# Two-layer encoder with windowed attention, gated convolution branch and gated feed-forward

A Trainium2 kernel in Tile, and a series of changes to it. Each change is traced through the code, then its result is given.

Each of the `DEPTH` = 2 layers normalises the rows, projects keys, values and queries, runs windowed attention interleaved with a convolution branch, merges the two through sigmoid gates, and ends with a gated feed-forward block. TensorE multiplies F32R operands that are split into a high and a low part, and the sigmoid-gate columns of `w_in` and the matrices `w_gate` and `w_up` are multiplied by a seven-product block scheme in `Pair`, driven by `run_pairs` over a list that `orders` builds. Most weights arrive by DMA in `raw` tiles (three slots) and are split into `hl` tiles (eight slots) by ScalarE with VectorE or an accumulating DMA. Sums live in eight PSUM banks, and operands and activations in 22 `u4` slots. Semaphores and slots are assigned automatically, so the order in which the code first writes the tiles of a tag decides who gets a slot next.

## The inputs

The reference program's inputs, by name, type and shape:

~~~text
x: float32 [1, 512, 1024]
g_pre_mix: float32 [2, 1024]
w_in: float32 [2, 1024, 6656]
attn_sink: float32 [2, 16]
conv_w: float32 [2, 3, 1024]
w_attn_proj: float32 [2, 1024, 1024]
w_conv_proj: float32 [2, 1024, 1024]
w_out: float32 [2, 1024, 1024]
g_post_mix: float32 [2, 1024]
g_pre_ffn: float32 [2, 1024]
w_gate: float32 [2, 1024, 2816]
w_up: float32 [2, 1024, 2816]
w_down: float32 [2, 2816, 1024]
g_post_ffn: float32 [2, 1024]
~~~

## The kernel

This version passes the check below.

~~~python
from contextlib import ExitStack
import numpy as np
import concourse.bass as bass
import concourse.tile as tile
from concourse import mybir
from concourse.masks import make_identity
from concourse._compat import with_exitstack
F32 = mybir.dt.float32
F32R = mybir.dt.float32r
BF16 = mybir.dt.bfloat16
AF = mybir.ActivationFunctionType
ALU = mybir.AluOpType
P = 128
D = 1024
T = 512
KT = D // P
NT = T // P
DEPTH = 2
HEADS = 16
HD = 64
KV = 4
GROUP = HEADS // KV
ROT = HD // 4
DFF = 2816
FT = DFF // P
EPS = 1e-6
AHEAD = 5
FAR = 8
LEAD = 12
NEG = -1e30
THETA = 500000.0
Q0, K0, V0 = 0, 1024, 1280
CB0, CC0, CX0 = 1536, 2560, 3584
GA0, GB0 = 4608, 5632
def shape_constants():
    pos = np.arange(T, dtype=np.float32)
    inv = np.power(
        np.float32(THETA), -np.arange(0, ROT, 2, dtype=np.float32) / np.float32(ROT)
    ).astype(np.float32)
    ang = (pos[:, None] * inv[None, :]).astype(np.float32).astype(np.float64)
    cos, sin = np.cos(ang).T, np.sin(ang).T
    half = ROT // 2
    c = np.ones((P, T), np.float32)
    s = np.zeros((P, T), np.float32)
    for h in range(P // HD):
        c[h * HD : h * HD + half] = cos
        c[h * HD + half : h * HD + ROT] = cos
        s[h * HD : h * HD + half] = -sin
        s[h * HD + half : h * HD + ROT] = sin
    q, k = np.arange(P)[:, None], np.arange(P)[None, :]
    mask = np.zeros((P, 3 * P), np.float32)
    mask[:, :P][k < q] = NEG
    mask[:, 2 * P :][k > q] = NEG
    return np.concatenate([c, s, mask], axis=1)
SWAP = [(i + ROT // 2) % ROT if i < ROT else i for i in range(32)]
@with_exitstack
def encoder(ctx: ExitStack, tc: tile.TileContext, a, out):
    nc = tc.nc
    cp = ctx.enter_context(tc.tile_pool(name="cp", bufs=1))
    wp = ctx.enter_context(tc.tile_pool(name="wp", bufs=1))
    up = ctx.enter_context(tc.tile_pool(name="up", bufs=1))
    sp = ctx.enter_context(tc.tile_pool(name="sp", bufs=1))
    pp = ctx.enter_context(tc.tile_pool(name="pp", bufs=8, space=bass.MemoryType.PSUM))
    E = mybir.EngineType
    def in_order(*engines):
        return tc.manual_schedule(engines=set(engines))
    names = {}
    def nm(s):
        names[s] = names.get(s, -1) + 1
        return f"{s}_{names[s]}"
    def bank():
        return pp.tile([P, 512], F32, tag="bank", name=nm("bank"))
    def unit(shape, dtype=F32R):
        return up.tile(shape, dtype, tag="u4", bufs=22, name=nm("u4"))
    def t4(shape, dtype=F32):
        return sp.tile(shape, dtype, tag="t4", bufs=6, name=nm("t4"))
    def t2(shape, dtype=F32):
        return sp.tile(shape, dtype, tag="t2", bufs=6, name=nm("t2"))
    def small(n, s="sm"):
        return sp.tile([P, n], F32, tag=s, bufs=4, name=nm(s))
    ident = cp.tile([P, P], F32, name="ident")
    make_identity(nc, ident)
    half = cp.tile([P, 1], F32, name="half")
    nc.vector.memset(half, -0.5)
    tab = cp.tile([P, 2 * T + 3 * P], F32, name="tab")
    cos, sin, mask = tab[:, :T], tab[:, T : 2 * T], tab[:, 2 * T :]
    sink = cp.tile([P, DEPTH * HEADS], F32, name="sink")
    cw = cp.tile([P, DEPTH, 3, KT], F32, name="cw")
    cw_rows = sp.tile([DEPTH * 3 * KT, P], F32, tag="t2", bufs=6, name="cw_rows")
    def load_constants():
        nc.sync.dma_start(tab, a["tab"])
        nc.sync.dma_start(sink, a["attn_sink"].rearrange("l h -> (l h)").partition_broadcast(P))
        nc.sync.dma_start(cw_rows, a["conv_w"].rearrange("l j (c p) -> (l j c) p", p=P))
    def taps():
        pt = bank()
        rows = DEPTH * 3 * KT
        nc.tensor.transpose(pt[:, :rows], cw_rows, ident[:rows, :rows])
        nc.vector.tensor_copy(cw.rearrange("p l j c -> p (l j c)"), pt[:, :rows])
    ycd = [tc.dram_tile([P, KT, T], F32, name=f"ycd{i}") for i in range(DEPTH)]
    xd = [tc.dram_tile([T, D], F32, name=f"xd{i}") for i in range(2 * DEPTH - 1)]
    def split_w(raw, h, lo, eng=nc.vector):
        nc.scalar.copy(h, raw)
        eng.tensor_tensor(out=lo, in0=raw, in1=h.bitcast(F32), op=ALU.subtract)
    def split_by_dma(h, lo, src):
        nc.scalar.copy(h, src)
        nc.scalar.activation(lo, src, AF.Copy, scale=-1.0)
        nc.gpsimd.dma_start(out=lo.bitcast(F32), in_=src, accum_op=ALU.add)
    def raw_tile():
        return wp.tile([P, 1024], F32, tag="raw", bufs=3, name=nm("raw"))
    def load_cols(w, c0, n, k0=0):
        raw = raw_tile()
        k = 1024 // n
        nc.sync.dma_start(
            raw.rearrange("p (k c) -> p k c", k=k),
            w[k0 * P : (k0 + k) * P, c0 : c0 + n].rearrange("(k p) c -> p k c", p=P),
        )
        return raw
    def hl_tile():
        return wp.tile([P, 2, 512], F32R, tag="hl", bufs=8, name=nm("hl"))
    def split_cols(raw, n):
        tiles = []
        for hf in range(2):
            hl = hl_tile()
            split_w(raw[:, hf * 512 : hf * 512 + 512], hl[:, 0], hl[:, 1])
            tiles.append(hl.rearrange("p a (k c) -> p a k c", c=n))
        per = 512 // n
        return lambda part, k: tiles[k // per][:, part, k % per]
    def w_cols(w, c0):
        return split_cols(load_cols(w, c0, P), P)
    def w_rows(w, k, resident):
        raw = raw_tile()
        nc.sync.dma_start(raw, w[k * P : (k + 1) * P, :])
        halves = []
        for hf in range(2):
            hl = unit([P, 2, 512]) if resident else hl_tile()
            split_w(raw[:, hf * 512 : hf * 512 + 512], hl[:, 0], hl[:, 1])
            halves.append(hl)
        return halves
    def mm3(acc, wh, wl, xh, xl, first, last, goes_on=False):
        nc.tensor.matmul(acc, wh, xl, start=first, stop=False, skip_group_check=goes_on)
        nc.tensor.matmul(acc, wl, xh, start=False, stop=False, skip_group_check=goes_on)
        nc.tensor.matmul(acc, wh, xh, start=False, stop=last, skip_group_check=goes_on)
    def gemm_steps(w, c0, xs):
        hl = w_cols(w, c0)
        acc = bank()
        for k in range(KT):
            mm3(acc, hl(0, k), hl(1, k), xs(k, 0), xs(k, 1), k == 0, k == KT - 1)
            yield
        return acc
    def run(steps):
        while True:
            try:
                next(steps)
            except StopIteration as e:
                return e.value
    def gemm(w, c0, xs):
        return run(gemm_steps(w, c0, xs))
    def gemm_half(accs, hls, xs, h):
        ts = slice(h * 256, h * 256 + 256)
        for acc, hl in zip(accs, hls):
            for k in range(KT):
                mm3(acc[:, ts], hl(0, k), hl(1, k), xs(k, 0)[:, ts], xs(k, 1)[:, ts], k == 0, k == KT - 1)
    def split_to(h, lo, src):
        nc.scalar.copy(h, src)
        nc.vector.tensor_tensor(out=lo, in0=src, in1=h.bitcast(F32), op=ALU.subtract)
    def g_tile(g):
        t = t4([P, D])
        nc.sync.dma_start(t, g.partition_broadcast(P))
        return t
    def rstd(ss):
        v = small(1, "v")
        nc.vector.tensor_scalar(v, ss, EPS, None, op0=ALU.add)
        return inv_sqrt(v)
    def inv_sqrt(v):
        r = small(1, "r")
        nc.gpsimd.tensor_tensor(out=r, in0=v, in1=half, op=ALU.pow)
        return r
    def square_sum(src, n):
        junk = t2([P, n], BF16)
        s = small(1, "ss")
        nc.scalar.activation(junk, src, AF.Square, scale=1.0 / 32.0, accum_out=s)
        return s
    def scale_rows(x, r, g):
        nc.vector.scalar_tensor_tensor(x, x, r, g, op0=ALU.mult, op1=ALU.mult)
    def pre_norm(x, g, xs):
        r = rstd(square_sum(x, D))
        nc.vector.scalar_tensor_tensor(xs, x, r, g, op0=ALU.mult, op1=ALU.mult)
    def turn(t, xs, hT):
        ts = slice(t * P, (t + 1) * P)
        for hf in range(2):
            pt = bank()
            for j in range(4):
                nc.tensor.transpose(
                    pt[:, j * P : (j + 1) * P], xs[:, (4 * hf + j) * P : (4 * hf + j + 1) * P], ident
                )
            ks = slice(4 * hf, 4 * hf + 4)
            split_to(hT[:, 0, ks, ts], hT[:, 1, ks, ts], pt.rearrange("p (k c) -> p k c", k=4))
    def post_norm(accs, x, g, f, store=None):
        cs = [slice(hf * 512, hf * 512 + 512) for hf in range(2)]
        with in_order(E.DVE):
            ss = square_sum(accs[0], 512)
            v0, v = small(1, "v"), small(1, "v")
            nc.vector.tensor_scalar(v0, ss, EPS, None, op0=ALU.add)
            nc.vector.tensor_tensor(out=f[:, cs[0]], in0=accs[0], in1=g[:, cs[0]], op=ALU.mult)
            ss = square_sum(accs[1], 512)
            nc.vector.tensor_tensor(out=v, in0=ss, in1=v0, op=ALU.add)
            r = inv_sqrt(v)
            nc.vector.tensor_tensor(out=f[:, cs[1]], in0=accs[1], in1=g[:, cs[1]], op=ALU.mult)
            for c in cs[::-1] if store else [slice(0, D)]:
                nc.vector.scalar_tensor_tensor(x[:, c], f[:, c], r, x[:, c], op0=ALU.mult, op1=ALU.add)
                if store:
                    store(c)
    def down(w, n, keep, act, after, turned, ahead=lambda: None):
        accs = [[bank() for _ in range(2)] for _ in range(NT)]
        def step(t, k, hf, hl, ak):
            ts = slice(t * P, (t + 1) * P)
            mm3(accs[t][hf], ak[0][:, ts], ak[1][:, ts], hl[:, 0], hl[:, 1], k == 0, k == n - 1)
        for k in range(n - keep):
            halves, ak = w_rows(w, k, False), act(k)
            for t in range(NT):
                for hf in range(2):
                    step(t, k, hf, halves[hf], ak)
        kept = [(act(k), w_rows(w, k, True)) for k in range(n - keep, n)]
        ahead()
        for t in range(NT):
            for hf in range(2):
                for i, (ak, halves) in enumerate(kept):
                    step(t, n - keep + i, hf, halves[hf], ak)
                if hf == 0 and t > 1:
                    turned(t - 2)
            after(t, accs[t])
    def h_tile():
        return up.tile([P, 2, KT, T], F32R, tag="h", bufs=1, name=nm("h"))
    def xs_of(hT):
        return lambda k, part: hT[:, part, k, :]
    TH = T // 2
    KH = KT // 2
    def row_of(op, k):
        n = KH // len(op)
        return op[k // n][:, :, k % n]
    def put_parts(op, src, split, cs=slice(0, TH)):
        n = KH // len(op)
        for i, x in enumerate(op):
            split(x[:, 0, :, cs], x[:, 1, :, cs], src[:, i * n : i * n + n])
    class Mixed:
        def __init__(self, hT):
            self.part = {
                (i, j): tuple(hT[:, part, i * KH : i * KH + KH, j * TH : j * TH + TH] for part in range(2))
                for i in range(2) for j in range(2)
            }
            whole = lambda i, j: [hT[:, :, i * KH : i * KH + KH, j * TH : j * TH + TH]]
            self.ops = {1: whole(0, 0), 2: whole(1, 0), 3: whole(1, 1), 7: whole(0, 1)}
        def op(self, p):
            return self.ops[p]
        def sums(self):
            def whole(i, j):
                h, lo = (x.bitcast(F32) for x in self.part[i, j])
                x = t4([P, KH, TH])
                nc.vector.tensor_tensor(out=x, in0=h, in1=lo, op=ALU.add)
                return x
            def put(p, x):
                if p not in self.ops:
                    self.ops[p] = [unit([P, 2, KH // 2, TH]) for _ in range(2)]
                put_parts(self.ops[p], x, split_to)
            x12 = whole(0, 1)
            x11 = whole(0, 0)
            nc.vector.tensor_tensor(out=x11, in0=x11, in1=x12, op=ALU.subtract)
            put(5, x11)
            x22 = whole(1, 1)
            nc.vector.tensor_tensor(out=x12, in0=x22, in1=x12, op=ALU.subtract)
            nc.vector.scalar_tensor_tensor(x22, x22, -1.0, x11, op0=ALU.mult, op1=ALU.subtract)
            put(6, x22)
            put(7, x12)
            x21 = whole(1, 0)
            nc.vector.scalar_tensor_tensor(x21, x22, -1.0, x21, op0=ALU.mult, op1=ALU.subtract)
            put(4, x21)
    class Rights:
        def __init__(self):
            self.h = up.tile([P, 4, 2, KH, TH], F32R, tag="h", bufs=1, name=nm("h"))
            self.ops = {p: [self.h[:, i]] for i, p in enumerate((1, 2, 3, 5))}
            self.x = {}
        def op(self, p):
            if p not in self.ops:
                self.ops[p] = [unit([P, 2, KH // 2, TH]) for _ in range(2)]
            return self.ops[p]
        def full(self, name):
            if name not in self.x:
                self.x[name] = unit([P, KH, TH], F32)
            return self.x[name]
        def turn(self, t, xs):
            cs = slice(t % 2 * P, t % 2 * P + P)
            pts = []
            for hf in range(2):
                pt = bank()
                for j in range(4):
                    nc.tensor.transpose(
                        pt[:, j * P : (j + 1) * P], xs[:, (4 * hf + j) * P : (4 * hf + j + 1) * P], ident
                    )
                pts.append(pt.rearrange("p (k c) -> p k c", k=KH))
            if t < 2:
                for p, name, pt in ((1, "11", pts[0]), (2, "21", pts[1])):
                    x = self.full(name)[:, :, cs]
                    nc.scalar.copy(x, pt)
                    self.put(p, x, cs)
                return
            x11, x22, x12 = (self.full(n)[:, :, cs] for n in ("11", "22", "12"))
            nc.vector.tensor_tensor(out=x11, in0=x11, in1=pts[0], op=ALU.subtract)
            self.put(5, x11, cs)
            nc.scalar.copy(x22, pts[1])
            nc.vector.tensor_tensor(out=x12, in0=x22, in1=pts[0], op=ALU.subtract)
        def put(self, p, src, cs):
            put_parts(self.op(p), src, split_by_dma if p in (7, 4) else split_to, cs)
        def sums(self, t):
            cs = slice(t % 2 * P, t % 2 * P + P)
            x11, x21, x22, x12 = (self.full(n)[:, :, cs] for n in ("11", "21", "22", "12"))
            self.put(3, x22, cs)
            nc.vector.scalar_tensor_tensor(x22, x22, -1.0, x11, op0=ALU.mult, op1=ALU.subtract)
            self.put(6, x22, cs)
            self.put(7, x12, cs)
            nc.vector.scalar_tensor_tensor(x21, x22, -1.0, x21, op0=ALU.mult, op1=ALU.subtract)
            self.put(4, x21, cs)
    class Pair:
        wide = False
        tiles = 1
        by_dma = ()
        def __init__(self, r, w0, c0, w1, c1):
            self.r, self.at = r, ((w0, c0), (w1, c1))
            self.raw, self.hl, self.done, self.halves = [None, None], {}, set(), 0
        def load(self, n, raw):
            self.raw[n] = raw
            w, c = self.at[n]
            nc.sync.dma_start(
                raw.rearrange("p (k c) -> p k c", k=KT), w[:, c : c + P].rearrange("(k p) c -> p k c", p=P)
            )
        def need(self, p):
            if self.raw[0] is None:
                self.load(0, raw_tile())
            if self.raw[1] is None and p not in (2, 1):
                self.load(1, unit([P, 1024], F32))
        def prep(self, p):
            if p in self.done:
                return
            if p == 3:
                self.prep(6)
            if p == 7:
                self.prep(3)
            self.done.add(p)
            self.need(p)
            l11, l12 = self.raw[0][:, :512], self.raw[0][:, 512:]
            if p not in (2, 1):
                l21, l22 = self.raw[1][:, :512], self.raw[1][:, 512:]
            if p == 5:
                self.sums = [t2([P, 512]) for _ in range(2)]
            add = lambda out, x, y: nc.vector.tensor_tensor(out=out, in0=x, in1=y, op=ALU.add)
            if p == 2:
                src = l12
            elif p == 1:
                src = l11
            elif p == 4:
                src = l22
            elif p == 5:
                src = self.sums[0]
                add(src, l21, l22)
            elif p == 6:
                src = self.sums[1]
                add(src, self.sums[0], l11)
            elif p == 3:
                src = self.sums[0]
                add(src, self.sums[1], l12)
            else:
                src = self.sums[1]
                add(src, l11, l21)
            hl = hl_tile()
            if p in self.by_dma:
                split_by_dma(hl[:, 0], hl[:, 1], src)
            else:
                split_w(src, hl[:, 0], hl[:, 1])
            self.hl[p] = hl.rearrange("p a (k c) -> p a k c", c=P)
        def product(self, p):
            if p == 2:
                self.ab = bank()
                self.b = self.ab if self.wide else self.ab[:, TH:]
            elif p == 1:
                self.a = bank() if self.wide else self.ab[:, :TH]
                self.v = t4([P, 4, TH])
                self.out0, self.out1 = (self.v[:, i : i + 2].rearrange("p a t -> p (a t)") for i in (2, 0))
            elif p == 5:
                self.c = bank() if self.wide else bank()[:, :TH]
            acc = self.b if p == 2 else self.c if p in (5, 3) else self.a
            hl, op, new = self.hl.pop(p), self.r.op(p), p in (2, 1, 5)
            wide = acc.shape[-1] == T
            if wide:
                for k in range(KH):
                    nc.tensor.matmul(
                        acc.rearrange("p (a t) -> p a t", a=2), hl[:, 0, k], row_of(op, k),
                        start=new and k == 0, stop=False, skip_group_check=True,
                    )
            for k in range(KH):
                x = row_of(op, k)
                if wide:
                    nc.tensor.matmul(
                        acc[:, :TH], hl[:, 1, k], x[:, 0], start=False, stop=k == KH - 1, skip_group_check=True
                    )
                else:
                    mm3(acc, hl[:, 0, k], hl[:, 1, k], x[:, 0], x[:, 1], new and k == 0, k == KH - 1, not new)
            if p == 2:
                return
            v0, v1, v2, v3 = (self.v[:, i] for i in range(4))
            if p == 1:
                self.total(v0, self.a)
                self.plus(v2, v0, self.b)
            elif p == 5:
                self.total(v1, self.c)
            elif p in (6, 3):
                if p == 6:
                    self.total(v0, self.a)
                self.halves += 1
                if self.halves == 2:
                    self.plus(v3, v0, self.c)
                    self.first()
            elif p == 7:
                if wide:
                    nc.vector.tensor_tensor(out=v1, in0=acc[:, TH:], in1=v1, op=ALU.add)
                nc.vector.scalar_tensor_tensor(v1, acc[:, :TH], -1.0, v1, op0=ALU.mult, op1=ALU.subtract)
            elif p == 4:
                if wide:
                    self.total(v0, acc)
                    self.a = v0
                self.second()
        def total(self, v, acc):
            if acc.shape[-1] == T:
                nc.scalar.copy(v, acc[:, TH:])
                nc.vector.tensor_tensor(out=v, in0=acc[:, :TH], in1=v, op=ALU.add)
            else:
                nc.scalar.copy(v, acc)
        def plus(self, out, x, acc):
            nc.vector.tensor_tensor(out=out, in0=acc[:, :TH], in1=x, op=ALU.add)
            if acc.shape[-1] == T:
                nc.vector.tensor_tensor(out=out, in0=acc[:, TH:], in1=out, op=ALU.add)
        def first(self):
            pass
        def second(self):
            pass
    EARLY = 5
    READY = 3
    SOON = 2
    def orders(n, early, lag):
        after = {1: 2, 6: 1, 7: 6, 4: 7, 3: 5}
        seq, at, opened = [], {}, 0
        def free(i, p):
            before = after.get(p)
            if before is None:
                return True
            if (i, before) not in at:
                return False
            return p == 1 or len(seq) - at[i, before] >= lag
        for i in range(early):
            seq += [(i, 2), (i, 1)]
            at[i, 2], at[i, 1] = len(seq) - 2, len(seq) - 1
        for i, p in ((0, 5), (1, 5)) if early < 3 else ((0, 5), (1, 5), (2, 5), (0, 3), (1, 3)):
            at[i, p] = len(seq)
            seq.append((i, p))
        opened = early
        while len(seq) < 7 * n:
            left = [i for i in range(opened) if (i, 4) not in at]
            pick = next(
                ((i, p) for i in left for p in (5, 6, 3, 7, 4) if (i, p) not in at and free(i, p) and (p != 4 or (i, 3) in at)), None
            )
            if opened < n and (len(left) < (2 if opened == n - 1 else 2) or pick is None):
                for p in (2, 1):
                    at[opened, p] = len(seq)
                    seq.append((opened, p))
                opened += 1
                continue
            if pick is None:
                pick = next((i, p) for i in left for p in (5, 6, 3, 7, 4) if (i, p) not in at)
            at[pick] = len(seq)
            seq.append(pick)
        return seq
    def run_pairs(pairs, seq, before=lambda n: None):
        for n, (i, p) in enumerate(seq):
            before(n)
            for j, q in seq[n : n + 2 * AHEAD]:
                pairs[j].need(q)
            for far in (True, False):
                left = FAR if far else AHEAD
                for j, q in seq[n : n + FAR]:
                    left -= pairs[j].tiles
                    if left < 0:
                        break
                    if not far or q in pairs[j].by_dma:
                        pairs[j].prep(q)
            pairs[i].product(p)
    hT = h_tile()
    g = t4([P, D])
    normed = [t4([P, D]) for _ in range(NT)]
    xsrc = a["x"]
    seq = orders(FT, EARLY, 3)
    merge_seq = []
    for n, item in enumerate(orders(KT, 2, 3)):
        tiles = range(5) if n == 0 else [5 + (n - 20) // 12] if n >= 20 and (n - 20) % 12 == 0 else []
        merge_seq += [(KT + m, 0) for m in tiles if m < KT] + [item]
    for l in range(DEPTH):
        w_in = a["w_in"][l]
        xs = xs_of(hT)
        def rope(acc):
            r1, r2 = t2([P, T]), t2([P, T])
            nc.vector.stream_shuffle(r2, acc, SWAP)
            nc.vector.tensor_tensor(out=r1, in0=acc, in1=cos, op=ALU.mult)
            nc.vector.tensor_tensor(out=r2, in0=r2, in1=sin, op=ALU.mult)
            nc.vector.tensor_tensor(out=r1, in0=r1, in1=r2, op=ALU.add)
            return r1
        lo_p, hi_p = slice(0, HD), slice(HD, P)
        kk = []
        def key_tile(acc):
            kr = rope(acc)
            for own, other in ((lo_p, hi_p), (hi_p, lo_p)):
                u = unit([P, 2, T])
                nc.scalar.copy(u[own, 0], kr[own])
                nc.scalar.copy(u[other, 0], kr[own])
                for to in (own, other):
                    nc.vector.tensor_tensor(out=u[to, 1], in0=kr[own], in1=u[own, 0].bitcast(F32), op=ALU.subtract)
                kk.append(u)
        vv = [unit([P, 2, KV, 2, HD]) for _ in range(2)]
        va = [None] * NT
        def value_product(t, ks=range(KT)):
            if ks[0] == 0:
                va[t] = bank()[:, : KV * HD]
            ts = slice(t * P, (t + 1) * P)
            for k in ks:
                h = hv[k // 4]
                mm3(va[t], xs(k, 0)[:, ts], xs(k, 1)[:, ts], h(0, k % 4), h(1, k % 4), k == 0, k == KT - 1)
        def value_split(t):
            dst = vv[t // 2][:, t % 2]
            split_to(dst[:, :, 0], dst[:, :, 1], va[t].rearrange("p (g d) -> p g d", g=KV))
        def value_tile(t):
            value_product(t)
            value_split(t)
        if l == 0:
            with in_order(E.PE, E.Activation, E.DVE, E.Pool, E.SP):
                idle = bank()
                def warm(n):
                    for _ in range(n):
                        nc.tensor.transpose(idle[:, :P], ident, ident)
                warm(30)
                raws = []
                for t in range(NT):
                    nc.sync.dma_start(normed[t], a["x"][t * P : (t + 1) * P, :])
                    if t == 0:
                        nc.sync.dma_start(g, a["g_pre_mix"][0].partition_broadcast(P))
                    if t < 3:
                        raws.append(load_cols(w_in, *((V0, KV * HD, t * KT // 2) if t < 2 else (K0, P))))
                r0 = rstd(square_sum(normed[0], D))
                for c in (slice(0, 512), slice(512, D)):
                    scale_rows(normed[0][:, c], r0, g[:, c])
                hv = [split_cols(raws[0], KV * HD)]
                turn(0, normed[0], hT)
                warm(8)
                r1 = rstd(square_sum(normed[1], D))
                raws.append(load_cols(w_in, K0 + P, P))
                load_constants()
                scale_rows(normed[1], r1, g)
                hv.append(split_cols(raws[1], KV * HD))
                value_product(0, range(KT // 2))
                r2 = rstd(square_sum(normed[2], D))
                turn(1, normed[1], hT)
                value_product(0, range(KT // 2, KT))
                scale_rows(normed[2], r2, g)
                hk = [split_cols(raws[2], P)]
                value_product(1)
                value_split(0)
                scale_rows(normed[3], rstd(square_sum(normed[3], D)), g)
                hk.append(split_cols(raws[3], P))
                ka = [bank(), bank()]
                gemm_half(ka[:1], hk[:1], xs, 0)
                turn(2, normed[2], hT)
                value_split(1)
                gemm_half(ka[1:], hk[1:], xs, 0)
                turn(3, normed[3], hT)
                value_product(2)
                value_product(3)
                value_split(2)
                value_split(3)
            taps()
        else:
            hv = [split_cols(load_cols(w_in, V0, KV * HD, i * KT // 2), KV * HD) for i in range(2)]
            hk = [w_cols(w_in, K0 + i * P) for i in range(2)]
            value_tile(0)
            value_tile(1)
            turn(2, normed[2], hT)
            ka = [bank(), bank()]
            gemm_half(ka[:1], hk[:1], xs, 0)
            value_tile(2)
            turn(3, normed[3], hT)
            gemm_half(ka[1:], hk[1:], xs, 0)
            value_tile(3)
        gemm_half(ka, hk, xs, 1)
        for acc in ka:
            key_tile(acc)
        qs = [None] * KT
        def query_tile(n):
            acc = yield from gemm_steps(w_in, Q0 + n * P, xs)
            qr = rope(acc)
            u = unit([P, 2, T])
            for i, (own, other) in enumerate(((lo_p, hi_p), (hi_p, lo_p))):
                nc.scalar.copy(u[own, i], qr[own])
                nc.vector.tensor_tensor(out=u[other, i], in0=qr[own], in1=u[own, i].bitcast(F32), op=ALU.subtract)
            qs[n] = u
        def blocks(b):
            return max(b - 1, 0), min(b + 1, NT - 1)
        def scores(at, i0):
            g, b = at["unit"]
            lo_b, hi_b = blocks(b)
            w = (hi_b - lo_b + 1) * P
            m0 = (lo_b - (b - 1)) * P
            if i0 == 0:
                at["m"] = small(GROUP, "m")
                at["p"] = []
            ps = t4([P, 2, 3 * P])
            m = at["m"]
            for i in (i0, i0 + 1):
                s = bank()
                q = qs[2 * g + i // 2][:, i % 2, b * P : (b + 1) * P]
                for part in range(2):
                    nc.tensor.matmul(
                        s[:, :w], q, kk[g][:, 1 - part, lo_b * P : lo_b * P + w], start=part == 0, stop=part == 1
                    )
                h = l * HEADS + GROUP * g + i
                p = ps[:, i % 2, :w]
                nc.vector.tensor_tensor_reduce(
                    out=p, in0=s[:, :w], in1=mask[:, m0 : m0 + w], scale=HD**-0.5,
                    scalar=sink[:, h : h + 1], op0=ALU.add, op1=ALU.max, accum_out=m[:, i : i + 1],
                )
                at["p"].append(p)
        def softmax(at):
            g, b = at["unit"]
            sk = sink[:, l * HEADS + GROUP * g : l * HEADS + GROUP * (g + 1)]
            neg = small(GROUP, "neg")
            nc.vector.tensor_scalar(neg, at["m"], -1.0, None, op0=ALU.mult)
            es = small(GROUP, "es")
            nc.vector.tensor_tensor(out=es, in0=sk, in1=neg, op=ALU.add)
            den = small(GROUP, "den")
            for i, p in enumerate(at["p"]):
                nc.scalar.activation(p, p, AF.Exp, bias=neg[:, i : i + 1], accum_out=den[:, i : i + 1])
            nc.scalar.activation(es, es, AF.Exp)
            rd = small(GROUP, "rd")
            nc.vector.tensor_tensor(out=rd, in0=den, in1=es, op=ALU.add)
            nc.vector.reciprocal(rd, rd)
            for i, p in enumerate(at["p"]):
                if i % 2:
                    nc.scalar.activation(p, p, AF.Copy, scale=rd[:, i : i + 1])
                else:
                    nc.vector.tensor_scalar(p, p, rd[:, i : i + 1], None, op0=ALU.mult)
        def weights(at, n):
            pt = bank()
            for i, p in enumerate(at["p"]):
                nc.tensor.transpose(pt[:, i * P : (i + 1) * P], p[:, n * P : (n + 1) * P], ident)
            hl = t4([P, 2, T], F32R)
            split_to(hl[:, 0], hl[:, 1], pt)
            at["hl"] = hl
        def values(at, n):
            g, b = at["unit"]
            lo_b, hi_b = blocks(b)
            if n == 0:
                at["o"] = bank()
            o, hl, kb = at["o"], at["hl"], lo_b + n
            v = vv[kb // 2][:, kb % 2, g].rearrange("p a d -> p (a d)")
            for part in range(2):
                nc.tensor.matmul(
                    o, v, hl[:, 1 - part], start=n == 0 and part == 0, stop=kb == hi_b and part == 1
                )
            if kb < hi_b:
                return
            ov = o.rearrange("p (n i c) -> p n i c", n=2, i=2)
            tmp = t2([P, 2, P])
            r = t2([P, 2, P])
            with in_order(E.Activation, E.DVE):
                nc.scalar.copy(tmp[lo_p], ov[hi_p, :, 0])
                nc.scalar.copy(tmp[hi_p], ov[lo_p, :, 1])
                nc.vector.tensor_tensor(out=r[hi_p], in0=ov[hi_p, :, 1], in1=tmp[hi_p], op=ALU.add)
                nc.vector.tensor_tensor(out=r[lo_p], in0=ov[lo_p, :, 0], in1=tmp[lo_p], op=ALU.add)
            for n in range(2):
                u = qs[2 * g + n]
                split_to(u[:, 0, b * P : (b + 1) * P], u[:, 1, b * P : (b + 1) * P], r[:, n])
        cy = [None] * KT
        held = {}
        def conv_job(c, which):
            if which == 0:
                acc = yield from gemm_steps(w_in, CX0 + c * P, xs)
                cx = t2([P, T])
                nc.scalar.copy(cx, acc)
                held["cx"] = cx
            elif which == 1:
                acc = yield from gemm_steps(w_in, CC0 + c * P, xs)
                u = t2([P, T + 2])
                nc.gpsimd.memset(u[:, 0:1], 0.0)
                nc.gpsimd.memset(u[:, T + 1 : T + 2], 0.0)
                nc.vector.tensor_tensor(out=u[:, 1 : T + 1], in0=acc, in1=held["cx"], op=ALU.mult)
                y = t2([P, T])
                nc.scalar.activation(y, u[:, :T], AF.Copy, scale=cw[:, l, 0, c : c + 1])
                for j in (1, 2):
                    nc.vector.scalar_tensor_tensor(
                        y, u[:, j : j + T], cw[:, l, j, c : c + 1], y, op0=ALU.mult, op1=ALU.add
                    )
                held["y"] = y
            else:
                acc = yield from gemm_steps(w_in, CB0 + c * P, xs)
                y = held["y"]
                nc.vector.tensor_tensor(out=y, in0=acc, in1=y, op=ALU.mult)
                u = unit([P, 2, T])
                split_to(u[:, 0], u[:, 1], y)
                cy[c] = u
        def conv_proj(m):
            acc = yield from gemm_steps(a["w_conv_proj"][l], m * P, lambda k, part: cy[k][:, part])
            y = t2([P, T])
            nc.scalar.copy(y, acc)
            nc.sync.dma_start(ycd[l][:, m], y)
        def products():
            for c in range(KT):
                if 2 + c < KT:
                    yield from query_tile(2 + c)
                for i in range(3):
                    yield from conv_job(c, i)
            for m in range(KT):
                yield from conv_proj(m)
        units = [{"unit": (g, b)} for g in range(KV) for b in range(NT)]
        pieces = [[lambda: scores(units[0], 0)], [lambda: (scores(units[0], 2), softmax(units[0]))], [], [], []]
        behind = None
        for i, at in enumerate(units):
            lo_b, hi_b = blocks(at["unit"][1])
            ahead = units[i + 1] if i + 1 < len(units) else None
            for n in range(hi_b - lo_b + 1):
                first, second = [], []
                if behind:
                    second.append(lambda f=behind: values(*f))
                if ahead and n == 0:
                    first.append(lambda ahead=ahead: scores(ahead, 0))
                second.append(lambda at=at, n=n: weights(at, n))
                if ahead and n == 0:
                    second.append(lambda ahead=ahead: (scores(ahead, 2), softmax(ahead)))
                pieces += [first, second]
                behind = (at, n)
        pieces += [[], [lambda: values(*behind)]]
        for n in range(2):
            run(query_tile(n))
        steps = products()
        total, done = (KT - 2 + 4 * KT) * KT, 0
        for _ in range(LEAD):
            next(steps)
        total -= LEAD
        for i, piece in enumerate(pieces):
            for f in piece:
                f()
            while done * len(pieces) < total * (i + 1):
                next(steps, None)
                done += 1
        run(steps)
        mix, ya, yc = [None] * KT, [None] * KT, [None] * KT
        mixed = Mixed(hT)
        class Projected:
            by_dma, tiles = (), 2
            def __init__(self, m):
                self.m, self.raw, self.hl = m, None, None
            def need(self, p):
                if self.raw is None:
                    self.raw = load_cols(a["w_attn_proj"][l], self.m * P, P)
            def prep(self, p):
                self.need(p)
                if self.hl is None:
                    self.hl = split_cols(self.raw, P)
            def product(self, p):
                m = self.m
                if m % 2 == 0:
                    held["ya"] = unit([P, 2, T], F32)
                ya[m] = held["ya"][:, m % 2]
                acc = bank()
                for k in range(KT):
                    mm3(acc, self.hl(0, k), self.hl(1, k), qs[k][:, 0], qs[k][:, 1], k == 0, k == KT - 1)
                nc.scalar.copy(ya[m], acc)
        def parts_of(x):
            u = unit([P, 2, T])
            split_to(u[:, 0], u[:, 1], x)
            return u[:, 0], u[:, 1]
        class Gates(Pair):
            by_dma, wide = (4, 2, 1), True
            def product(self, p):
                super().product(p)
                m = self.m
                if p == 2 and m % 2 == 0:
                    u = unit([P, 2, T], F32)
                    nc.sync.dma_start(u, ycd[l][:, m : m + 2])
                    yc[m], yc[m + 1] = u[:, 0], u[:, 1]
            def first(self):
                nc.scalar.activation(self.out0, self.out0, AF.Sigmoid)
                nc.vector.tensor_tensor(out=self.out0, in0=self.out0, in1=ya[self.m], op=ALU.mult)
            def second(self):
                m, out = self.m, self.out1
                nc.scalar.activation(out[:, :TH], self.a, AF.Sigmoid, scale=-1.0)
                nc.scalar.activation(out[:, TH:], out[:, TH:], AF.Sigmoid)
                nc.vector.tensor_tensor(out=out, in0=out, in1=yc[m], op=ALU.mult)
                if m < SOON:
                    nc.vector.tensor_tensor(out=out, in0=out, in1=self.out0, op=ALU.add)
                    mix[m] = parts_of(out)
                    return
                if (m - SOON) % 2 == 0:
                    held["mix"] = unit([P, 2, T], F32)
                mix[m] = held["mix"][:, (m - SOON) % 2]
                nc.vector.tensor_tensor(out=mix[m], in0=out, in1=self.out0, op=ALU.add)
        gates = []
        for m in range(KT):
            gates.append(Gates(mixed, w_in, GA0 + m * P, w_in, GB0 + m * P))
            gates[m].m = m
        mixed.sums()
        run_pairs(gates + [Projected(m) for m in range(KT)], merge_seq)
        r = Rights()
        gpo, gpr = g_tile(a["g_post_mix"][l]), g_tile(a["g_pre_ffn"][l])
        src, dst = xsrc, xd[2 * l]
        normed2 = [None] * NT
        def after_mix(t, accs):
            x, f = t4([P, D]), t4([P, D])
            nc.sync.dma_start(x, src[t * P : (t + 1) * P, :])
            post_norm(accs, x, gpo, f)
            nc.sync.dma_start(dst[t * P : (t + 1) * P, :], x)
            pre_norm(x, gpr, f)
            normed2[t] = f
            if t == 1:
                for p in (2, 1):
                    pairs[READY].prep(p)
        act = [None] * FT
        class Gated(Pair):
            def first(self):
                nc.scalar.activation(self.out0, self.out0, AF.Silu)
            def second(self):
                f = self.f
                if f % 2 == 0:
                    held["act"] = unit([P, 2, T], F32)
                out = act[f] = held["act"][:, f % 2]
                nc.vector.scalar_tensor_tensor(
                    out[:, :TH], self.a, -1.0, self.out0[:, :TH], op0=ALU.mult, op1=ALU.mult
                )
                nc.gpsimd.tensor_tensor(out=out[:, TH:], in0=self.v[:, 1], in1=self.out0[:, TH:], op=ALU.mult)
        pairs = []
        for f in range(FT):
            pairs.append(Gated(r, a["w_gate"][l], f * P, a["w_up"][l], f * P))
            pairs[f].f = f
            if READY <= f < EARLY:
                pairs[f].by_dma = (2, 1)
            if f >= EARLY:
                pairs[f].by_dma, pairs[f].wide = (4, 2), True
        def ahead():
            for i in range(READY):
                pairs[i].load(0, raw_tile())
            pairs[0].load(1, unit([P, 1024], F32))
            for i in range(READY, EARLY):
                pairs[i].load(0, unit([P, 1024], F32))
            pairs[1].load(1, unit([P, 1024], F32))
            for i, p in seq[: 2 * READY]:
                pairs[i].prep(p)
        with in_order(E.Pool):
            down(
                a["w_out"][l], KT, 5, lambda k: mix[k] if k < SOON else parts_of(mix[k]), after_mix,
                lambda t: r.turn(t, normed2[t]), ahead,
            )
            for p in (2, 1):
                pairs[READY + 1].prep(p)
        xsrc = dst
        def turn_rest(n):
            if n == 1:
                r.turn(2, normed2[2])
                pairs[0].prep(5)
            if n == 2 * EARLY - 2:
                r.turn(3, normed2[3])
                pairs[1].prep(5)
                r.sums(2)
                r.sums(3)
        run_pairs(pairs, seq, turn_rest)
        last = l == DEPTH - 1
        gpo = g_tile(a["g_post_ffn"][l])
        if not last:
            hT = h_tile()
            gpr = g_tile(a["g_pre_mix"][l + 1])
        src, dst = xsrc, out if last else xd[2 * l + 1]
        normed = [None] * NT
        def after_ffn(t, accs):
            x, f = t4([P, D]), t4([P, D])
            nc.sync.dma_start(x, src[t * P : (t + 1) * P, :])
            if last:
                ts = slice(t * P, (t + 1) * P)
                post_norm(accs, x, gpo, f, lambda c: (nc.scalar if c.start else nc.sync).dma_start(dst[ts, c], x[:, c]))
                return
            post_norm(accs, x, gpo, f)
            nc.sync.dma_start(dst[t * P : (t + 1) * P, :], x)
            pre_norm(x, gpr, f)
            normed[t] = f
        def turned(t):
            if not last:
                turn(t, normed[t], hT)
        down(a["w_down"][l], FT, 6, lambda k: parts_of(act[k]), after_ffn, turned)
        xsrc = dst
_INS = [
    "x", "g_pre_mix", "w_in", "attn_sink", "conv_w", "w_attn_proj", "w_conv_proj", "w_out",
    "g_post_mix", "g_pre_ffn", "w_gate", "w_up", "w_down", "g_post_ffn",
]
def kernel(**inputs):
    import concourse.bacc as bacc
    from concourse.bass_utils import run_bass_kernel_spmd as run
    nc = bacc.Bacc("TRN2", target_bir_lowering=False, num_devices=1)
    arrays, aps = {}, {}
    for name in _INS:
        v = np.ascontiguousarray(inputs[name])
        if name == "x":
            v = v.reshape(T, D)
        arrays[f"in_{name}_dram"] = v
        aps[name] = nc.dram_tensor(f"in_{name}_dram", v.shape, mybir.dt.from_np(v.dtype), kind="ExternalInput").ap()
    tab = shape_constants()
    arrays["tab_dram"] = tab
    aps["tab"] = nc.dram_tensor("tab_dram", tab.shape, F32, kind="ExternalInput").ap()
    out = nc.dram_tensor("out_0_dram", (T, D), F32, kind="ExternalOutput").ap()
    with tile.TileContext(nc) as tc:
        encoder(tc, aps, out)
    r = run(nc, [arrays], core_ids=[0])
    return r.results[0]["out_0_dram"].reshape(1, T, D)
~~~

## The check

Each version is built for the chip and then run in the instruction-level simulator with its race detector on. The run must end, and the outputs must be finite and agree with the reference within bounds. A version can fail by a data race (a PSUM bank conflict among them), a semaphore race, a deadlock, NaN or inf, wrong values, a read of memory that it has not written, or a refusal by the build. The simulator fills memory that was never written with NaN and refuses most reads of bytes that still belong to an earlier tile. Tile gives a tile its slot at its first write; tiles of one tag take their slots in the order in which the code first writes them, while other ready work may be reordered; a deadlock over slots is found when the kernel is built.

## Change 1, to the kernel above

~~~diff
--- before.py
+++ after.py
@@ -321,7 +321,6 @@
             self.put(4, x21, cs)
     class Pair:
         wide = False
-        tiles = 1
         by_dma = ()
         def __init__(self, r, w0, c0, w1, c1):
             self.r, self.at = r, ((w0, c0), (w1, c1))
@@ -377,27 +376,31 @@
                 split_w(src, hl[:, 0], hl[:, 1])
             self.hl[p] = hl.rearrange("p a (k c) -> p a k c", c=P)
         def product(self, p):
-            if p == 2:
-                self.ab = bank()
-                self.b = self.ab if self.wide else self.ab[:, TH:]
+            if p in (2, 5) and self.wide:
+                acc = bank()
+                if p == 2:
+                    self.b = acc
+                else:
+                    self.c = acc
+            elif p == 2:
+                two = bank()
+                self.a, self.b = two[:, :TH], two[:, TH:]
+            elif p == 5:
+                self.c = bank()[:, :TH]
             elif p == 1:
-                self.a = bank() if self.wide else self.ab[:, :TH]
+                if self.wide:
+                    self.a = bank()
                 self.v = t4([P, 4, TH])
                 self.out0, self.out1 = (self.v[:, i : i + 2].rearrange("p a t -> p (a t)") for i in (2, 0))
-            elif p == 5:
-                self.c = bank() if self.wide else bank()[:, :TH]
             acc = self.b if p == 2 else self.c if p in (5, 3) else self.a
             hl, op, new = self.hl.pop(p), self.r.op(p), p in (2, 1, 5)
-            wide = acc.shape[-1] == T
-            if wide:
-                for k in range(KH):
+            for k in range(KH):
+                x = row_of(op, k)
+                if self.wide:
                     nc.tensor.matmul(
-                        acc.rearrange("p (a t) -> p a t", a=2), hl[:, 0, k], row_of(op, k),
+                        acc.rearrange("p (a t) -> p a t", a=2), hl[:, 0, k], x,
                         start=new and k == 0, stop=False, skip_group_check=True,
                     )
-            for k in range(KH):
-                x = row_of(op, k)
-                if wide:
                     nc.tensor.matmul(
                         acc[:, :TH], hl[:, 1, k], x[:, 0], start=False, stop=k == KH - 1, skip_group_check=True
                     )
@@ -419,23 +422,23 @@
                     self.plus(v3, v0, self.c)
                     self.first()
             elif p == 7:
-                if wide:
-                    nc.vector.tensor_tensor(out=v1, in0=acc[:, TH:], in1=v1, op=ALU.add)
-                nc.vector.scalar_tensor_tensor(v1, acc[:, :TH], -1.0, v1, op0=ALU.mult, op1=ALU.subtract)
+                if self.wide:
+                    nc.vector.tensor_tensor(out=v1, in0=self.a[:, TH:], in1=v1, op=ALU.add)
+                nc.vector.scalar_tensor_tensor(v1, self.a[:, :TH], -1.0, v1, op0=ALU.mult, op1=ALU.subtract)
             elif p == 4:
-                if wide:
-                    self.total(v0, acc)
+                if self.wide:
+                    self.total(v0, self.a)
                     self.a = v0
                 self.second()
         def total(self, v, acc):
-            if acc.shape[-1] == T:
+            if self.wide:
                 nc.scalar.copy(v, acc[:, TH:])
                 nc.vector.tensor_tensor(out=v, in0=acc[:, :TH], in1=v, op=ALU.add)
             else:
                 nc.scalar.copy(v, acc)
         def plus(self, out, x, acc):
             nc.vector.tensor_tensor(out=out, in0=acc[:, :TH], in1=x, op=ALU.add)
-            if acc.shape[-1] == T:
+            if self.wide:
                 nc.vector.tensor_tensor(out=out, in0=acc[:, TH:], in1=out, op=ALU.add)
         def first(self):
             pass
@@ -443,7 +446,7 @@
             pass
     EARLY = 5
     READY = 3
-    SOON = 2
+    SOON = 0
     def orders(n, early, lag):
         after = {1: 2, 6: 1, 7: 6, 4: 7, 3: 5}
         seq, at, opened = [], {}, 0
@@ -482,14 +485,11 @@
             before(n)
             for j, q in seq[n : n + 2 * AHEAD]:
                 pairs[j].need(q)
-            for far in (True, False):
-                left = FAR if far else AHEAD
-                for j, q in seq[n : n + FAR]:
-                    left -= pairs[j].tiles
-                    if left < 0:
-                        break
-                    if not far or q in pairs[j].by_dma:
-                        pairs[j].prep(q)
+            for j, q in seq[n : n + FAR]:
+                if q in pairs[j].by_dma:
+                    pairs[j].prep(q)
+            for j, q in seq[n : n + AHEAD]:
+                pairs[j].prep(q)
             pairs[i].product(p)
     hT = h_tile()
     g = t4([P, D])
@@ -498,7 +498,7 @@
     seq = orders(FT, EARLY, 3)
     merge_seq = []
     for n, item in enumerate(orders(KT, 2, 3)):
-        tiles = range(5) if n == 0 else [5 + (n - 20) // 12] if n >= 20 and (n - 20) % 12 == 0 else []
+        tiles = range(5) if n == 0 else [5 + (n - 6) // 8] if n >= 6 and (n - 6) % 8 == 0 else []
         merge_seq += [(KT + m, 0) for m in tiles if m < KT] + [item]
     for l in range(DEPTH):
         w_in = a["w_in"][l]
@@ -758,7 +758,7 @@
         mix, ya, yc = [None] * KT, [None] * KT, [None] * KT
         mixed = Mixed(hT)
         class Projected:
-            by_dma, tiles = (), 2
+            by_dma = ()
             def __init__(self, m):
                 self.m, self.raw, self.hl = m, None, None
             def need(self, p):
@@ -782,7 +782,7 @@
             split_to(u[:, 0], u[:, 1], x)
             return u[:, 0], u[:, 1]
         class Gates(Pair):
-            by_dma, wide = (4, 2, 1), True
+            by_dma, wide = (4,2), True
             def product(self, p):
                 super().product(p)
                 m = self.m
~~~

The change recasts `Pair.product` around `self.wide`, drops the `tiles` budget from `run_pairs`, sets `SOON` to 0, moves `Projected` items within `merge_seq`, and takes 1 out of `Gates.by_dma`. Two things are to be checked: whether each `self.a`, `self.b` and `self.c` holds the bank half its products accumulate in, and whether the order of first writes to `hl` tiles can be met with three `raw` slots.

With `wide` true, products 2, 1 and 5 take one 512-column bank each for `self.b`, `self.a` and `self.c`. Otherwise `two[:, :TH]` and `two[:, TH:]` are `self.a` and `self.b`, and half of another bank is `self.c`. Products 6, 7 and 4 add into `self.a`, and 3 into `self.c`. That place holds.

`merge_seq` begins with five `Projected` items, then (0, 2), (0, 1), (1, 2), (1, 1), (0, 5). At n = 0 the ten `need` calls load `raw` for Projected 0 to 4, gate 0 and gate 1. The `FAR` loop then preps what is in `by_dma`, (0, 2) and (1, 2), ahead of the `AHEAD` loop. The first `hl` tile is thus filled from gate 0's `raw`, the sixth load.

Projected 0, 1 and 2 hold the three slots. The fourth load needs one back, which takes a `split_cols`. Its `hl` tiles follow gate 0's in the tag's order, gate 0's waits for the sixth load, and the sixth follows the fourth. The circle is closed.

Verdict: it deadlocks.

Result: the version deadlocked.

~~~text
DeadlockException: Deadlock detected!
Tile raw_47_3290 (needed by I-3291, InstDMACopy from kernel.py::113) is waiting for a slot of tag 'raw' of pool 'wp' (bufs=3); all of that tag's slots are held by raw_44_3284, raw_45_3286, raw_46_3288.
If the tiles on a line above must be live at the same time, raise bufs= for their tag or give some of them another tag.
  line 919, in kernel: with tile.TileContext(nc) as tc:
~~~

## Change 2, to the kernel above

~~~diff
--- before.py
+++ after.py
@@ -320,7 +320,7 @@
             nc.vector.scalar_tensor_tensor(x21, x22, -1.0, x21, op0=ALU.mult, op1=ALU.subtract)
             self.put(4, x21, cs)
     class Pair:
-        wide = False
+        wide = late = False
         tiles = 1
         by_dma = ()
         def __init__(self, r, w0, c0, w1, c1):
@@ -385,24 +385,29 @@
                 self.v = t4([P, 4, TH])
                 self.out0, self.out1 = (self.v[:, i : i + 2].rearrange("p a t -> p (a t)") for i in (2, 0))
             elif p == 5:
-                self.c = bank() if self.wide else bank()[:, :TH]
+                self.c = bank() if self.wide or self.late else bank()[:, :TH]
+            elif p == 6 and self.late:
+                self.a = self.ab
             acc = self.b if p == 2 else self.c if p in (5, 3) else self.a
             hl, op, new = self.hl.pop(p), self.r.op(p), p in (2, 1, 5)
-            wide = acc.shape[-1] == T
-            if wide:
-                for k in range(KH):
+            for k in range(KH):
+                x = row_of(op, k)
+                if acc.shape[-1] == TH:
+                    mm3(acc, hl[:, 0, k], hl[:, 1, k], x[:, 0], x[:, 1], new and k == 0, k == KH - 1, not new)
+                elif p == 6 and self.late and k == 0:
+                    for half, part, y in ((1, 0, 1), (0, 1, 0), (0, 0, 0)):
+                        nc.tensor.matmul(
+                            acc[:, half * TH : half * TH + TH], hl[:, part, k], x[:, y],
+                            start=half == 1, stop=False, skip_group_check=True,
+                        )
+                else:
                     nc.tensor.matmul(
-                        acc.rearrange("p (a t) -> p a t", a=2), hl[:, 0, k], row_of(op, k),
+                        acc.rearrange("p (a t) -> p a t", a=2), hl[:, 0, k], x,
                         start=new and k == 0, stop=False, skip_group_check=True,
                     )
-            for k in range(KH):
-                x = row_of(op, k)
-                if wide:
                     nc.tensor.matmul(
                         acc[:, :TH], hl[:, 1, k], x[:, 0], start=False, stop=k == KH - 1, skip_group_check=True
                     )
-                else:
-                    mm3(acc, hl[:, 0, k], hl[:, 1, k], x[:, 0], x[:, 1], new and k == 0, k == KH - 1, not new)
             if p == 2:
                 return
             v0, v1, v2, v3 = (self.v[:, i] for i in range(4))
@@ -419,11 +424,11 @@
                     self.plus(v3, v0, self.c)
                     self.first()
             elif p == 7:
-                if wide:
+                if acc.shape[-1] == T:
                     nc.vector.tensor_tensor(out=v1, in0=acc[:, TH:], in1=v1, op=ALU.add)
                 nc.vector.scalar_tensor_tensor(v1, acc[:, :TH], -1.0, v1, op0=ALU.mult, op1=ALU.subtract)
             elif p == 4:
-                if wide:
+                if acc.shape[-1] == T:
                     self.total(v0, acc)
                     self.a = v0
                 self.second()
@@ -466,7 +471,7 @@
             pick = next(
                 ((i, p) for i in left for p in (5, 6, 3, 7, 4) if (i, p) not in at and free(i, p) and (p != 4 or (i, 3) in at)), None
             )
-            if opened < n and (len(left) < (2 if opened == n - 1 else 2) or pick is None):
+            if opened < n and (len(left) < 2 or pick is None):
                 for p in (2, 1):
                     at[opened, p] = len(seq)
                     seq.append((opened, p))
@@ -482,14 +487,11 @@
             before(n)
             for j, q in seq[n : n + 2 * AHEAD]:
                 pairs[j].need(q)
-            for far in (True, False):
-                left = FAR if far else AHEAD
-                for j, q in seq[n : n + FAR]:
-                    left -= pairs[j].tiles
-                    if left < 0:
-                        break
-                    if not far or q in pairs[j].by_dma:
-                        pairs[j].prep(q)
+            for j, q in seq[n : n + FAR]:
+                if q in pairs[j].by_dma:
+                    pairs[j].prep(q)
+            for j, q in seq[n : n + AHEAD]:
+                pairs[j].prep(q)
             pairs[i].product(p)
     hT = h_tile()
     g = t4([P, D])
~~~

The change adds a `late` flag with its own branches in `product`, merges the two matmul loops, and replaces the `tiles` budget in `run_pairs` with plain `FAR` and `AHEAD` windows. Two things are to be checked: whether the `hl` tiles that `prep` writes can be filled in that order with `raw` at three slots, and whether every `acc` still gets one clearing `start` before its other matmuls.

`merge_seq` opens with Projected 0 to 4, then (0, 2), (0, 1), (1, 2), (1, 1), (0, 5). At n = 0 the loop over `2 * AHEAD` = 10 items loads `raw` in that order: Projected 0, 1, 2, 3, 4, gate 0, gate 1. The loop over `FAR` = 8 items then preps what is in `by_dma`, which is (0, 2), (0, 1) and (1, 2). Projected 0 is prepped after them, in the `AHEAD` loop.

Projected 0, 1 and 2 fill the three `raw` slots. The load for Projected 3 needs a slot that a `split_cols` has finished reading. That split's `hl` tiles come fourth and later in their tag; the first, for (0, 2), is copied from gate 0's `raw`. Gate 0's load is the sixth and cannot precede the fourth. Each waits for the other, so the build stalls here.

As for `start`: `Pair` has `wide = late = False`, and later assignments set `by_dma` and `wide`. Products 2, 1 and 5 clear once at k = 0, and the others add.

Verdict: it deadlocks.

Result: the version deadlocked.

~~~text
DeadlockException: Deadlock detected!
Tile raw_47_3290 (needed by I-3291, InstDMACopy from kernel.py::113) is waiting for a slot of tag 'raw' of pool 'wp' (bufs=3); all of that tag's slots are held by raw_44_3284, raw_45_3286, raw_46_3288.
If the tiles on a line above must be live at the same time, raise bufs= for their tag or give some of them another tag.
  line 921, in kernel: with tile.TileContext(nc) as tc:
~~~

## Change 3, to the kernel above

~~~diff
--- before.py
+++ after.py
@@ -320,7 +320,7 @@
             nc.vector.scalar_tensor_tensor(x21, x22, -1.0, x21, op0=ALU.mult, op1=ALU.subtract)
             self.put(4, x21, cs)
     class Pair:
-        wide = False
+        wide = late = False
         tiles = 1
         by_dma = ()
         def __init__(self, r, w0, c0, w1, c1):
@@ -385,19 +385,18 @@
                 self.v = t4([P, 4, TH])
                 self.out0, self.out1 = (self.v[:, i : i + 2].rearrange("p a t -> p (a t)") for i in (2, 0))
             elif p == 5:
-                self.c = bank() if self.wide else bank()[:, :TH]
+                self.c = bank() if self.wide or self.late else bank()[:, :TH]
+            elif p == 6 and self.late:
+                self.a = self.ab
             acc = self.b if p == 2 else self.c if p in (5, 3) else self.a
             hl, op, new = self.hl.pop(p), self.r.op(p), p in (2, 1, 5)
-            wide = acc.shape[-1] == T
-            if wide:
-                for k in range(KH):
+            for k in range(KH):
+                x = row_of(op, k)
+                if self.wide:
                     nc.tensor.matmul(
-                        acc.rearrange("p (a t) -> p a t", a=2), hl[:, 0, k], row_of(op, k),
+                        acc.rearrange("p (a t) -> p a t", a=2), hl[:, 0, k], x,
                         start=new and k == 0, stop=False, skip_group_check=True,
                     )
-            for k in range(KH):
-                x = row_of(op, k)
-                if wide:
                     nc.tensor.matmul(
                         acc[:, :TH], hl[:, 1, k], x[:, 0], start=False, stop=k == KH - 1, skip_group_check=True
                     )
@@ -419,11 +418,11 @@
                     self.plus(v3, v0, self.c)
                     self.first()
             elif p == 7:
-                if wide:
+                if acc.shape[-1] == T:
                     nc.vector.tensor_tensor(out=v1, in0=acc[:, TH:], in1=v1, op=ALU.add)
                 nc.vector.scalar_tensor_tensor(v1, acc[:, :TH], -1.0, v1, op0=ALU.mult, op1=ALU.subtract)
             elif p == 4:
-                if wide:
+                if acc.shape[-1] == T:
                     self.total(v0, acc)
                     self.a = v0
                 self.second()
~~~

The change adds a class flag `late` to `Pair`, merges the two matmul loops of `product` into one, and tests `acc.shape` where the product 7 and 4 branches read a local `wide`. Two things are to be checked: whether the interleaved wide and half-width matmuls still sum every term after a single `start` on the bank, and whether `self.wide`, `late` and the width of `acc` agree for every product.

In the wide form each k issues `hl[:, 0, k]` over 512 columns, then `hl[:, 1, k]` over `acc[:, :TH]`. For products 2, 1 and 5 the very first matmul has `start` true. The Trainium skill's PSUM page says that it clears the written bits of the 2 KiB bank and overwrites, while later matmuls add where the bit is set. It sets all 512 columns, so the seven that follow add. The left half collects four wh·xh and four wl·xh terms, the right half four wh·xl: the terms of two loops, in another order.

`Pair` has `wide = late = False`. `Gates` sets `wide` True, and `pairs[f].by_dma, pairs[f].wide = (4, 2), True` follows construction for f ≥ 5. With `late` False, `self.c` is 512 columns exactly when `wide` is true, and `self.a` and `self.b` follow the same flag, with `TH` = 256 otherwise. `self.a = v0` comes in product 4, which `orders` places last in a pair, after `acc` is read. The flag and the width therefore agree for every product.

Verdict: it passes the check.

Result: the version passed the check.

## Change 4, to the kernel above

~~~diff
--- before.py
+++ after.py
@@ -419,16 +419,16 @@
                     self.plus(v3, v0, self.c)
                     self.first()
             elif p == 7:
-                if wide:
-                    nc.vector.tensor_tensor(out=v1, in0=acc[:, TH:], in1=v1, op=ALU.add)
-                nc.vector.scalar_tensor_tensor(v1, acc[:, :TH], -1.0, v1, op0=ALU.mult, op1=ALU.subtract)
+                if self.wide:
+                    nc.vector.tensor_tensor(out=v1, in0=self.a[:, TH:], in1=v1, op=ALU.add)
+                nc.vector.scalar_tensor_tensor(v1, self.a[:, :TH], -1.0, v1, op0=ALU.mult, op1=ALU.subtract)
             elif p == 4:
-                if wide:
-                    self.total(v0, acc)
+                if self.wide:
+                    self.total(v0, self.a)
                     self.a = v0
                 self.second()
         def total(self, v, acc):
-            if acc.shape[-1] == T:
+            if self.wide:
                 nc.scalar.copy(v, acc[:, TH:])
                 nc.vector.tensor_tensor(out=v, in0=acc[:, :TH], in1=v, op=ALU.add)
             else:
~~~

The change makes the product 7 and 4 branches and `total` test `self.wide`, where they tested the width of `acc`, and makes the two branches read `self.a`, where they read `acc`. Two things are to be checked: whether `self.a` is still the PSUM tile those products accumulated in when it is read, and whether `self.wide` matches the width of every `acc` handed to `total`.

The line `acc = self.b if p == 2 else self.c if p in (5, 3) else self.a` makes `acc` and `self.a` one object in products 7 and 4. `self.a` is set from a bank in product 1 and replaced by `self.a = v0` in product 4. There the replacement stands after `self.total(v0, self.a)`, so the total reads PSUM. `orders` takes 4 once 7 and `(i, 3)` are in `at`, and its fallback tries 5, 6, 3 and 7 first. So 4 is the seventh product of its pair, and 7 still meets the bank.

`total` is handed `self.a` in products 1 and 6, `self.c` in 5, and `self.a` in 4 under `if self.wide`. When `wide` is true these come from a plain `bank()`, 512 columns, which is `T`. When it is false they are `self.ab[:, :TH]` and `bank()[:, :TH]`, 256 columns. The flag is a class value in `Gates` and is set in the loop that builds `pairs`, before any product. `acc[:, TH:]` is thus read exactly where it exists.

Verdict: it passes the check.

Result: the version passed the check.

## Change 5, on top of change 4

~~~diff
--- before.py
+++ after.py
@@ -377,27 +377,31 @@
                 split_w(src, hl[:, 0], hl[:, 1])
             self.hl[p] = hl.rearrange("p a (k c) -> p a k c", c=P)
         def product(self, p):
-            if p == 2:
-                self.ab = bank()
-                self.b = self.ab if self.wide else self.ab[:, TH:]
+            if p in (2, 5) and self.wide:
+                acc = bank()
+                if p == 2:
+                    self.b = acc
+                else:
+                    self.c = acc
+            elif p == 2:
+                two = bank()
+                self.a, self.b = two[:, :TH], two[:, TH:]
+            elif p == 5:
+                self.c = bank()[:, :TH]
             elif p == 1:
-                self.a = bank() if self.wide else self.ab[:, :TH]
+                if self.wide:
+                    self.a = bank()
                 self.v = t4([P, 4, TH])
                 self.out0, self.out1 = (self.v[:, i : i + 2].rearrange("p a t -> p (a t)") for i in (2, 0))
-            elif p == 5:
-                self.c = bank() if self.wide else bank()[:, :TH]
             acc = self.b if p == 2 else self.c if p in (5, 3) else self.a
             hl, op, new = self.hl.pop(p), self.r.op(p), p in (2, 1, 5)
-            wide = acc.shape[-1] == T
-            if wide:
-                for k in range(KH):
+            for k in range(KH):
+                x = row_of(op, k)
+                if self.wide:
                     nc.tensor.matmul(
-                        acc.rearrange("p (a t) -> p a t", a=2), hl[:, 0, k], row_of(op, k),
+                        acc.rearrange("p (a t) -> p a t", a=2), hl[:, 0, k], x,
                         start=new and k == 0, stop=False, skip_group_check=True,
                     )
-            for k in range(KH):
-                x = row_of(op, k)
-                if wide:
                     nc.tensor.matmul(
                         acc[:, :TH], hl[:, 1, k], x[:, 0], start=False, stop=k == KH - 1, skip_group_check=True
                     )
@@ -428,7 +432,7 @@
                     self.a = v0
                 self.second()
         def total(self, v, acc):
-            if self.wide:
+            if acc.shape[-1] == T:
                 nc.scalar.copy(v, acc[:, TH:])
                 nc.vector.tensor_tensor(out=v, in0=acc[:, :TH], in1=v, op=ALU.add)
             else:
~~~

The change rewrites how `product` takes banks for `self.a`, `self.b` and `self.c`, merges its matmul loops, and returns `total` to testing `acc.shape`. Two things are to be checked: whether the halves of `two` can share a bank without one product's `start` disturbing a sum still in progress, and whether the interleaved wide matmuls leave the same sum in `acc` as separate loops.

In a narrow pair product 2 puts 12 matmuls into `two[:, TH:]`, and product 1 puts 12 into `two[:, :TH]`, each group with one `start`. By the Trainium skill's PSUM page the second `start` clears the written bits of the whole bank but leaves the data. `orders` appends (i, 2) before (i, 1), and both write one bank, so `self.b` is complete by then. It takes no further matmul, since `acc` is `self.b` for product 2 alone, and `self.plus(v2, v0, self.b)` reads the data. Products 6, 7 and 4 add to `self.a` with `new` false; 5 and 3 use another bank.

In a wide pair the k = 0 matmul with `start` covers all 512 columns, and seven more only add. The left half receives four wh·xh and four wl·xh terms, the right half four wh·xl, as separate loops would give it; the order of the additions is all that differs. `total` sees 512 columns for a wide `self.a` or `self.c` and 256 for a narrow one, so its test on `acc.shape[-1]` picks the matching branch.

Verdict: it passes the check.

Result: the version passed the check.

## Change 6, on top of change 5

~~~diff
--- before.py
+++ after.py
@@ -320,7 +320,7 @@
             nc.vector.scalar_tensor_tensor(x21, x22, -1.0, x21, op0=ALU.mult, op1=ALU.subtract)
             self.put(4, x21, cs)
     class Pair:
-        wide = False
+        wide = late = False
         tiles = 1
         by_dma = ()
         def __init__(self, r, w0, c0, w1, c1):
@@ -342,8 +342,6 @@
                 return
             if p == 3:
                 self.prep(6)
-            if p == 7:
-                self.prep(3)
             self.done.add(p)
             self.need(p)
             l11, l12 = self.raw[0][:, :512], self.raw[0][:, 512:]
@@ -397,7 +395,15 @@
             hl, op, new = self.hl.pop(p), self.r.op(p), p in (2, 1, 5)
             for k in range(KH):
                 x = row_of(op, k)
-                if self.wide:
+                if acc.shape[-1] == TH:
+                    mm3(acc, hl[:, 0, k], hl[:, 1, k], x[:, 0], x[:, 1], new and k == 0, k == KH - 1, not new)
+                elif p == 6 and self.late and k == 0:
+                    for half, part, y in ((1, 0, 1), (0, 1, 0), (0, 0, 0)):
+                        nc.tensor.matmul(
+                            acc[:, half * TH : half * TH + TH], hl[:, part, k], x[:, y],
+                            start=half == 1, stop=False, skip_group_check=True,
+                        )
+                else:
                     nc.tensor.matmul(
                         acc.rearrange("p (a t) -> p a t", a=2), hl[:, 0, k], x,
                         start=new and k == 0, stop=False, skip_group_check=True,
@@ -405,8 +411,6 @@
                     nc.tensor.matmul(
                         acc[:, :TH], hl[:, 1, k], x[:, 0], start=False, stop=k == KH - 1, skip_group_check=True
                     )
-                else:
-                    mm3(acc, hl[:, 0, k], hl[:, 1, k], x[:, 0], x[:, 1], new and k == 0, k == KH - 1, not new)
             if p == 2:
                 return
             v0, v1, v2, v3 = (self.v[:, i] for i in range(4))
@@ -423,12 +427,12 @@
                     self.plus(v3, v0, self.c)
                     self.first()
             elif p == 7:
-                if self.wide:
-                    nc.vector.tensor_tensor(out=v1, in0=self.a[:, TH:], in1=v1, op=ALU.add)
-                nc.vector.scalar_tensor_tensor(v1, self.a[:, :TH], -1.0, v1, op0=ALU.mult, op1=ALU.subtract)
+                if acc.shape[-1] == T:
+                    nc.vector.tensor_tensor(out=v1, in0=acc[:, TH:], in1=v1, op=ALU.add)
+                nc.vector.scalar_tensor_tensor(v1, acc[:, :TH], -1.0, v1, op0=ALU.mult, op1=ALU.subtract)
             elif p == 4:
-                if self.wide:
-                    self.total(v0, self.a)
+                if acc.shape[-1] == T:
+                    self.total(v0, acc)
                     self.a = v0
                 self.second()
         def total(self, v, acc):
~~~

The change drops the call `self.prep(3)` from `prep` for product 7, adds an unset flag `late`, and picks matmul and read branches by the width of `acc`. Two things are to be checked: whether `self.sums[1]` is always read for product 3 before product 7 overwrites it, and whether the width of `acc` selects the matmul form that its bank and operand need.

`prep` for 6 writes `self.sums[1]`, for 3 reads it in `add(src, self.sums[1], l12)`, and for 7 overwrites it. The `by_dma` tuples hold 4, 2 and 1, so 3 and 7 are prepped in the near pass, which walks `seq` in order. `orders` tries (5, 6, 3, 7, 4), and 5 is always free, so a pair's 5 is placed before its 6. The lag is 3 both from 5 to 3 and from 6 to 7, so when 7 is free, 3 is free too and is tried first. The fallback keeps that order. Hence 3 is prepped before 7. The early (0, 3) and (1, 3) stand before their 6, and `if p == 3` still calls `self.prep(6)`.

Narrow accumulators have `TH` = 256 columns and take `mm3` with `x[:, 0]` and `x[:, 1]`. Wide ones have 512, which `"p (a t) -> p a t"` splits into two halves for the two-part `x`. `late` is False from `Pair`, so the special branch is not entered. In products 7 and 4 `acc` is still `self.a`'s bank.

Verdict: it passes the check.

Result: the version passed the check.

## Change 7, to the kernel above

~~~diff
--- before.py
+++ after.py
@@ -482,14 +482,11 @@
             before(n)
             for j, q in seq[n : n + 2 * AHEAD]:
                 pairs[j].need(q)
-            for far in (True, False):
-                left = FAR if far else AHEAD
-                for j, q in seq[n : n + FAR]:
-                    left -= pairs[j].tiles
-                    if left < 0:
-                        break
-                    if not far or q in pairs[j].by_dma:
-                        pairs[j].prep(q)
+            for j, q in seq[n : n + FAR]:
+                if q in pairs[j].by_dma:
+                    pairs[j].prep(q)
+            for j, q in seq[n : n + AHEAD]:
+                pairs[j].prep(q)
             pairs[i].product(p)
     hT = h_tile()
     g = t4([P, D])
@@ -498,7 +495,7 @@
     seq = orders(FT, EARLY, 3)
     merge_seq = []
     for n, item in enumerate(orders(KT, 2, 3)):
-        tiles = range(5) if n == 0 else [5 + (n - 20) // 12] if n >= 20 and (n - 20) % 12 == 0 else []
+        tiles = range(4) if n == 0 else [4 + (n - 6) // 8] if n >= 6 and (n - 6) % 8 == 0 else []
         merge_seq += [(KT + m, 0) for m in tiles if m < KT] + [item]
     for l in range(DEPTH):
         w_in = a["w_in"][l]
~~~

The change replaces the `tiles` budget in `run_pairs` with plain `FAR` and `AHEAD` windows over `seq`, and spreads the `Projected` items differently through `merge_seq`. Two things are to be checked: whether every `ya[m]` is produced before `Gates.first` reads it, and whether the order in which `prep` first writes `hl` tiles can be met given the order of loads into the three `raw` slots.

Projected 0 to 3 stand at the front of `merge_seq`, and 4, 5, 6 and 7 before items 6, 14, 22 and 30 of `orders(KT, 2, 3)`. `Gates.first` runs at the later of a pair's products 6 and 3. Working `orders` through gives items 7, 10, 21 and 24 for pairs 0 to 3 and item 34 for pair 4. Every `ya[m]` is therefore in place before it is read.

At n = 0 the ten `need` calls load `raw` for Projected 0, 1, 2, 3, then gate 0, then gate 1. The `FAR` loop covers eight items and preps (0, 2), (0, 1), (1, 2) and (1, 1), all in `by_dma`, before the `AHEAD` loop reaches Projected 0. The first `hl` tile is thus copied from gate 0's `raw`, the fifth load.

Projected 0, 1 and 2 occupy the three slots. The fourth load, for Projected 3, needs one freed by a `split_cols`. That split writes `hl` tiles which come after gate 0's in the tag. Gate 0's waits for the fifth load, which follows the fourth. All of them wait.

Verdict: it deadlocks.

Result: the version deadlocked.

~~~text
DeadlockException: Deadlock detected!
Tile raw_47_3290 (needed by I-3291, InstDMACopy from kernel.py::113) is waiting for a slot of tag 'raw' of pool 'wp' (bufs=3); all of that tag's slots are held by raw_44_3284, raw_45_3286, raw_46_3288.
If the tiles on a line above must be live at the same time, raise bufs= for their tag or give some of them another tag.
  line 916, in kernel: with tile.TileContext(nc) as tc:
~~~
